# A change to a kernel

A Trainium2 kernel in raw Bass. Each change is traced through the code before it is run; then its result is given, and at the end why.

## The inputs

From the reference program:

~~~python
D_MODEL = 1024
BATCH = 1
SEQ = 512
DEPTH = 1
N_META = 16
POOL_WIDTH = D_MODEL // 2
POOL_WINDOWS = (2, 4, 8, 16)
POOL_GROUP = POOL_WIDTH // len(POOL_WINDOWS)
N_HEADS = 8
HEAD_DIM = 64
ATTN_WIDTH = N_HEADS * HEAD_DIM
Q_BLOCK = 128
RMS_EPS = 1e-6
IN_SIZES = (POOL_WIDTH, POOL_WIDTH, ATTN_WIDTH, ATTN_WIDTH, ATTN_WIDTH, ATTN_WIDTH, N_HEADS, D_MODEL, D_MODEL)
N_IN = 2 * POOL_WIDTH + 4 * ATTN_WIDTH + N_HEADS + 2 * D_MODEL
CHUNK = 64
TOKEN_BLOCK = 128
EPS = 1e-6
SB_HEADS = 8
SB_HEAD_DIM = 64
SB_WIDTH = SB_HEADS * SB_HEAD_DIM
MLA_HEADS = 8
MLA_NOPE_DIM = 64
MLA_ROPE_DIM = 32
MLA_QK_DIM = MLA_NOPE_DIM + MLA_ROPE_DIM
MLA_V_DIM = 64
MLA_Q_RANK = 384
MLA_KV_RANK = 256
MLA_WIDTH = MLA_HEADS * MLA_V_DIM
ROPE_THETA = 10000.0
MIX_WIDTH = SB_WIDTH + MLA_WIDTH
IN_SPLITS = (SB_WIDTH, 2 * SB_WIDTH, 3 * SB_WIDTH,
             3 * SB_WIDTH + MLA_Q_RANK,
             3 * SB_WIDTH + MLA_Q_RANK + MLA_KV_RANK)
PEER_HEADS = 8
PEER_N_KEYS = 128
def setup_inputs(seed=0):
    out = dict(first_inputs(seed))
    for name, value in second_inputs(seed + 1).items():
        if name != "x":
            out[name + "_2"] = value
    return out
def setup_inputs(seed=0):
    import zlib
    import numpy as np
    out = dict(_drawn_inputs(seed))
    spreads = {}
    factors = {'norm_g': 5.179,
     'attn_norm_2': 2.85,
     'cq_norm_2': 5.763,
     'ckv_norm_2': 3.749,
     'q_norm_2': 5.486,
     'k_norm_2': 6.265,
     'sb_out_norm_2': 5.436,
     'mla_out_norm_2': 5.411,
     'ffn_norm_2': 8.0,
     'peer_w_q_2': 5.318,
     'peer_sub_keys_2': 5.292,
     'peer_u_2': 5.856,
     'peer_v_2': 5.298}
    for name, (base, spread) in spreads.items():
        noise = np.random.default_rng([zlib.crc32(name.encode()), seed]).standard_normal(out[name].shape)
        drawn = base * np.exp(spread * noise) if base else spread * noise
        out[name] = __import__('jax').numpy.asarray(drawn.astype(out[name].dtype))
    for name, factor in factors.items():
        out[name] = (out[name] * factor).astype(out[name].dtype)
    return out
~~~

## The kernel

This version passes the check below. Parts that the changes do not touch are left out, as marked.

~~~python
from contextlib import ExitStack
import numpy as np
import concourse.bass as bass
from concourse import mybir
ALU = mybir.AluOpType
ACT = mybir.ActivationFunctionType
F32 = mybir.dt.float32
BF16 = mybir.dt.bfloat16
U32 = mybir.dt.uint32
I32 = mybir.dt.int32
AX = mybir.AxisListType.X
P = 128
D = 1024
T = 512
NT = T // P
META = 16
L = META + T
KC = D // P
H = 8
# ... lines 20 to 27 left out
NK = 128
TOPK = 16
# ... lines 30 to 33 left out
TP3 = float(np.float32(TWO_PI - TP1 - TP2))
MAGIC = 1.5 * 2**23
G = 2
TG = NT // G
W = TG * P
# ... lines 39 to 49 stand in the diff
        def sb(name, shape, dt=F32):
            return ctx.enter_context(nc.sbuf_tensor("sb_" + name, shape, dt))
        def sem(name):
            return ctx.enter_context(nc.semaphore(name))
        ident = sb("ident", [P, P])
        identb = sb("identb", [P, P], BF16)
        masks = sb("masks", [P, 3, P], BF16)
        ones = sb("ones", [P, 1])
# ... lines 58 to 61 left out
        qk_gain = sb("qk_gain", [P, 2, QK])
        stat = sb("stat", [P, 128])
        rstat = sb("rstat", [P, TG, 2, 2 * H])
        newton = sb("newton", [P, 2, 2 * H])
        pstat = sb("pstat", [P, 2, NT * H])
        negc = sb("negc", [H, L])
        freq = sb("freq", [P, ROPE // 2])
        trig = sb("trig", [P, 2, NT, ROPE // 2])
# ... lines 70 to 76 stand in the diff
        idx = sb("idx", [P, NT, H * TOPK], U32)
        soft = sb("soft", [P, NT, H * TOPK])
        coef = sb("coef", [P, NT, H * TOPK])
        wring = sb("wring", [P, SLOTS, SW])
        AW = nc.sbuf_bytes_remaining // 4 - 16
        arena = sb("arena", [P, AW])
        psum = ctx.enter_context(nc.psum_tensor("ps", [P, 8, 512], F32))
        def cut(at, *shape):
            n = int(np.prod(shape))
            assert at + n <= AW, (at, n, AW)
            v = arena[:, at:at + n]
            if len(shape) == 2:
                v = v.rearrange("p (a b) -> p a b", a=shape[0])
            elif len(shape) == 3:
                v = v.rearrange("p (a b c) -> p a b c", a=shape[0], b=shape[1])
            return v
        at = 0
        x1 = cut(at, TG, D); at += TG * D
        xn = cut(at, TG, D); at += TG * D
        keys_at = at
        sk, mk, sv, mv, mk_at = [], [], [], [], []
        for g in range(G):
            sk.append(cut(at, CH, W)); at += CH * W
            mk_at.append(at)
            mk.append(cut(at, H, W)); at += H * W
            sv.append(cut(at, TG, T)); at += TG * T
            mv.append(cut(at, TG, T)); at += TG * T
        first_at = keys_at + (at - keys_at) // 2
        kT = cut(first_at, CH, L)
# ... lines 106 to 111 stand in the diff
        cand = cut(at, 256)
        cand2 = cut(at + 256, 256)
        onehot = cut(at, 2, TOPK, TOPK); at += 512
        tops = cut(at, 2, TOPK); at += 2 * TOPK
        best = cut(at, TOPK); at += TOPK
# ... lines 117 to 122 left out
        tb = at
# ... lines 124 to 131 left out
        layer_end = gates_at + 2 * KC * W + 2 * L + 10 * P
# ... lines 133 to 150 left out
        rsq = [[cut(tb + KC * W + CH * W, 2, H, QK), cut(mk_at[g] + 2 * W, 2, H, QK)] for g in range(G)]
        Pb2 = cut(scratch, 2, T)
        PT2 = cut(scratch + 2 * T, 2, 4, P)
        soft_z = cut(scratch + 4 * T, 2, T)
        relu_z = cut(scratch + 6 * T, T)
        osq = cut(scratch + 7 * T, 2, 2, P)
        njunk = cut(scratch + 4 * T, D)
        xnT = cut(scratch + 8 * T, KC, P)
# ... lines 159 to 173 stand in the diff
        x_in = sem("x_in"); gain_in = sem("gain_in"); small_in = sem("small_in"); xres_in = sem("xres_in")
        grow_in = sem("grow_in"); consts = sem("consts"); pool_chain = sem("pool_chain")
        dense_done = sem("dense_done"); act_evac = sem("act_evac"); dve_evac = sem("dve_evac")
        act_chain = sem("act_chain"); dve_chain = sem("dve_chain")
        ss_done = sem("ss_done"); norm_rms = sem("norm_rms"); xn_done = sem("xn_done")
        tanh_done = sem("tanh_done"); pooled = sem("pooled"); decay_x = sem("decay_x")
        decay_ln = sem("decay_ln"); decay_done = sem("decay_done")
        s_done = sem("s_done"); max_done = sem("max_done"); exp_done = sem("exp_done")
        norm_done = sem("norm_done"); pT_done = sem("pT_done"); pT_copied = sem("pT_copied")
        pv_done = sem("pv_done"); y_done = sem("y_done"); merged_done = sem("merged_done")
        x1_done = sem("x1_done"); x1_ss = sem("x1_ss"); x1_rms = sem("x1_rms"); xn2_done = sem("xn2_done")
        rope_arg = sem("rope_arg"); trig_done = sem("trig_done")
        lat_ss = sem("lat_ss"); lat_rms = sem("lat_rms"); lat_norm = sem("lat_norm")
        row_sq = sem("row_sq"); rows_squared = sem("rows_squared"); row_rms = sem("row_rms")
        rope_done = sem("rope_done")
        osq_done = sem("osq_done"); og_done = sem("og_done"); oss_done = sem("oss_done")
        oms_done = sem("oms_done"); out_rms = sem("out_rms")
        s2_done = [sem("sb_scores"), sem("ml_scores")]; exp2_done = [sem("sb_exp"), sem("ml_exp")]
        ml_max = sem("ml_max"); ml_norm = sem("ml_norm")
        pT2_done = [sem("sb_pT"), sem("ml_pT")]; pT2_copied = [sem("sb_pT_copied"), sem("ml_pT_copied")]
        pv2_done = sem("pv2_done")
        z_abs = sem("z_abs"); sp_done = sem("sp_done"); zr_done = sem("zr_done")
        wo_done = sem("wo_done"); x2_added = sem("x2_added"); x2_sent = sem("x2_sent"); x2_back = sem("x2_back")
        p_ss = sem("p_ss"); p_rms = sem("p_rms"); p_xn = sem("p_xn"); prep_mm = sem("prep_mm")
        prep_evac = sem("prep_evac"); soft_in = sem("soft_in"); soft_exp = sem("soft_exp")
        idx_ready = sem("idx_ready"); top_done = sem("top_done")
        landed = [sem(f"gathered{i}") for i in range(NB)]
# ... lines 201 to 206 stand in the diff
            plan.append((bank, by))
        turn = [0]
        def ring(tag, by):
            group(tag, turn[0] % 8, by)
            turn[0] += 1
        evac_sem = {"A": act_evac, "V": dve_evac}
        def evac_count(tag):
            n = index[tag]
            by = plan[n][1]
            return evac_sem[by], sum(b == by for _, b in plan[:n + 1])
        def wait_evac(eng, tag):
            s, n = evac_count(tag)
            eng.wait_ge(s, n)
        def wait_group(eng, tag):
            eng.wait_ge(dense_done, index[tag] + 1)
        def bank(tag):
            return psum[:, plan[index[tag]][0], :]
        def wait_bank(pe, tag):
            n = index[tag]
            before = [m for m in range(n) if plan[m][0] == plan[n][0]]
            if before:
                by = plan[before[-1]][1]
                pe.wait_ge(evac_sem[by], sum(b == by for _, b in plan[:before[-1] + 1]))
# ... lines 230 to 295 left out
        PREP = [("xT", 0), ("xT", 1), ("q", 0), ("q", 1), ("s", 0), ("q", 2), ("s", 1), ("q", 3), ("s", 2), ("s", 3)]
        NP = len(PREP)
# ... lines 298 to 304 left out
        units, where = [], {}
# ... lines 306 to 311 left out
        def dense(tag):
            return dense_done, index[tag] + 1
        for g in range(G):
# ... lines 315 to 329 left out
            weight(f"sk{g}", chunks(w_in2[:, 512:1024]), 4, dense(f"sk{g}1"))
            weight(f"sv{g}", chunks(w_in2[:, 1024:1536]), 4, dense(f"sv{g}1"))
            if g == 0:
                weight("subk", a["peer_sub_keys_2"][0].rearrange("c h n d -> n (c h) d"), 16, dense("skT3"))
            for t in range(TG * g, TG * g + TG):
                for kind in range(2):
                    weight(f"wo{kind}{t}", chunks(a["w_o_2"][0][512 * kind:512 * kind + 512]), 2,
                           (wo_done, 4 * t + 3 + kind))
# ... lines 338 to 343 stand in the diff
            return wring[:, n % SLOTS, 0:c * w].rearrange("p (c w) -> p c w", c=c)
        def wk(name, k):
            n, k0 = [(n, k0) for n, k0, hi in where[name] if k0 <= k < hi][0]
            return slot(n)[:, k - k0, :]
        def wait_weight(pe, name, k):
            for n, k0, _ in where[name]:
                if k == k0:
                    pe.wait_ge(w_landed[n % SLOTS], 16 * (n // SLOTS + 1))
        ATT = [(i, h) for i in range(NT) for h in range(H)]
        NA = TG * H
        def wo_bank(i, n):
            return (7, 4, 5, 6)[n] if i % TG == TG - 1 else 7
        def scores_of(t):
            if t % TG == 0:
# ... lines 358 to 364 stand in the diff
            if i < NT - 1:
# ... lines 366 to 403 stand in the diff
            for n, (src, _) in enumerate(units):
                if n >= SLOTS:
                    sp.wait_ge(*units[n - SLOTS][1])
# ... lines 407 to 415 stand in the diff
                sp.wait_ge(acc_read, t + 1)
                sp.dma_start(out[0, t * P:(t + 1) * P, :], ostage[:]).then_inc(out_sent, 16)
            sp.wait_ge(out_sent, 16 * NT)
        @block.gpsimd
        def _(gp):
            count = [0]
            def link(ins):
                count[0] += 1
                ins.then_inc(pool_chain, 1)
                gp.wait_ge(pool_chain, count[0])
# ... lines 426 to 432 left out
            link(nc.gpsimd.memset(ident[:], 0.0))
            for m in (ident, identb):
                nc.gpsimd.affine_select(out=m[:], in_=m[:], compare_op=ALU.not_equal, fill=1.0, base=0,
                                        pattern=[[-1, P]], channel_multiplier=1)
            nc.gpsimd.affine_select(out=eye8[:], in_=eye8[:], compare_op=ALU.not_equal, fill=1.0, base=0,
                                    pattern=[[-1, H]], channel_multiplier=1)
# ... lines 439 to 445 stand in the diff
            def column(at, n, src):
                gp.dma_start(gains[:, at:at + n], src.rearrange("(c p) -> p c", p=P),
                             allow_slow_non_contiguous=True).then_inc(small_in, 16)
            gp.dma_start(f_w[:], chunks(w_in[:, F:F + H]), allow_slow_non_contiguous=True).then_inc(small_in, 16)
            gp.dma_start(gains[0:H, 40:41], a["b_forget"].rearrange("a h -> h a"),
                         allow_slow_non_contiguous=True).then_inc(small_in, 16)
            gp.dma_start(poolw[:], a["pool_w"][0].rearrange("g c d -> c g d")).then_inc(small_in, 16)
            column(GP, 4, a["pool_scale"][0])
            gp.dma_start(gain_row[:], a["final_norm_g"].partition_broadcast(P)).then_inc(small_in, 16)
# ... lines 455 to 457 left out
            column(GSB, 4, a["sb_out_norm_2"][0])
            column(GML, 4, a["mla_out_norm_2"][0])
            gp.dma_start(posi[:], a["positions_2"].rearrange("a (t p) -> p (a t)", p=P),
                         allow_slow_non_contiguous=True).then_inc(small_in, 16)
# ... lines 462 to 488 stand in the diff
        def _(act):
            done = [0]
            count = [0]
            def link(ins):
                count[0] += 1
                ins.then_inc(act_chain, 1)
                act.wait_ge(act_chain, count[0])
# ... lines 496 to 565 left out
            def first_attention(g):
                def copy_pT(n):
# ... lines 568 to 574 left out
                    nc.scalar.copy(PT[0:META, n % 2, 4, :], meta_ps(n, i)).then_inc(pT_copied, 1)
# ... lines 576 to 616 left out
            def second_dense(g):
# ... lines 618 to 622 left out
                for t in range(TG):
# ... lines 624 to 630 left out
                    act.sem_inc(act_evac, 1)
# ... lines 632 to 637 left out
                    act.sem_inc(act_evac, 1)
# ... lines 639 to 685 left out
            def evac_prep(t, n):
                kind, j = PREP[n]
                act.wait_ge(prep_mm, NP * t + n + 1)
# ... lines 689 to 700 left out
                nc.scalar.copy(dst, src).then_inc(prep_evac, 1)
# ... lines 702 to 704 left out
            def expert_norm(i):
                act.wait_ge(x2_added, 4 * i + 4)
# ... lines 707 to 712 left out
            def second_attention(g):
                first, end = NA * g, NA * g + NA
                def copy_pT2(p, kind):
                    i = ATT[p][0]
                    act.wait_ge(pT2_done[kind], p + 1)
                    if p:
                        act.wait_ge(pv2_done, p)
# ... lines 720 to 722 left out
                def softplus(p):
                    w = (ATT[p][0] + 1) * P
                    b = soft_z[:, p % 2, 0:w]
                    act.wait_ge(s2_done[0], p + 1)
                    if p >= 2:
                        act.wait_ge(zr_done, p - 1)
                    nc.scalar.activation(b, psum[:, p % 2, 0:w], ACT.Abs).then_inc(z_abs, 1)
# ... lines 730 to 732 left out
                def squares(q):
                    act.wait_ge(pv2_done, 2 * q + 2)
# ... lines 735 to 769 left out
                if g + 1 < G:
                    act.wait_ge(s2_done[0], end)
                    act.wait_ge(s2_done[1], end)
                    act.wait_ge(wo_done, 4 * i)
# ... lines 774 to 791 left out
            def gelu(k0, k1):
                t = k0 // H
                act.wait_ge(u_used, k1 * TOPK)
                cols = slice((k0 % H) * TOPK, (k0 % H + k1 - k0) * TOPK)
                nc.scalar.activation(coef[:, t, cols], coef[:, t, cols], ACT.Gelu).then_inc(gelu_done, k1 - k0)
# ... lines 797 to 807 left out
            def diagonals(k):
                t, c = divmod(k, H)
                act.wait_ge(coef_done, k + 1)
                for j in range(TOPK):
                    if on_vector(k, j):
                        continue
                    n, s = v_at[k, j], c * TOPK + j
                    if n >= 4:
# ... lines 816 to 829 stand in the diff
                            gelu(k, k + 1)
                            k += 1
        @block.vector
        def _(dve):
            done = [0]
            count = [0]
            def link(ins):
                count[0] += 1
                ins.then_inc(dve_chain, 1)
                dve.wait_ge(dve_chain, count[0])
# ... lines 840 to 843 left out
            def refine(r, total, n=1):
                rows_, w = r.shape
# ... lines 846 to 853 left out
            def prep_top(k):
                t, h = divmod(k, H)
                dve.wait_ge(prep_evac, NP * t + PREP.index(("s", h // 2)) + 1)
# ... lines 857 to 885 left out
                nc.vector.tensor_tensor(soft[:, t, cols], best[:], best[:, 0:1].to_broadcast([P, TOPK]),
                                        ALU.subtract).then_inc(soft_in, 1)
                nc.vector.tensor_scalar(posab[:, 0, :], posn[:], 4, None, ALU.logical_shift_right)
                link(nc.vector.tensor_scalar(posab[:, 1, :], posn[:], TOPK - 1, None, ALU.bitwise_and))
                link(nc.vector.tensor_copy(posf2[:], posab[:]))
                yield
# ... lines 892 to 898 stand in the diff
                                                   .to_broadcast([P, TOPK, TOPK]), ALU.mult)
                link(last)
                yield
                link(nc.vector.tensor_reduce(idxf[:, 0:2, :].rearrange("p a b -> p (a b)"),
                                             onehot.rearrange("p a b c -> p (a b) c"), AX, ALU.add))
                link(nc.vector.scalar_tensor_tensor(idxf[:, 2, :], idxf[:, 0, :], float(NK), idxf[:, 1, :], ALU.mult,
                                                    ALU.add))
                nc.vector.tensor_copy(idx[:, t, cols], idxf[:, 2, :]).then_inc(idx_ready, 1)
                topped[0] += 1
                yield
            def dots(k):
                t, c = divmod(k, H)
                for j in range(TOPK):
# ... lines 912 to 918 stand in the diff
            def weigh(k):
                t, c = divmod(k, H)
                cols = slice(c * TOPK, (c + 1) * TOPK)
                dve.wait_ge(soft_exp, k + 1)
                link(nc.vector.reciprocal(pstat[:, 1, k:k + 1], pstat[:, 0, k:k + 1]))
                dve.wait_ge(gelu_done, k + 1)
                nc.vector.scalar_tensor_tensor(coef[:, t, cols], coef[:, t, cols], pstat[:, 1, k:k + 1],
                                               soft[:, t, cols], ALU.mult, ALU.mult).then_inc(coef_done, 1)
            def rows_of_tile(t):
                return x2r[:, t, :] if t < TG else x1[:, t % TG, :]
            def added(k):
                t, c = divmod(k, H)
                for j in range(TOPK):
                    if not on_vector(k, j):
                        continue
                    n = place["v", k] + j
                    s = c * TOPK + j
                    dve.wait_ge(coef_done, k + 1)
# ... lines 937 to 956 stand in the diff
                        while k % H >= routed[k // H]:
                            yield
                        yield from prep_top(k)
                yield from tops_of(*range(H))
                yield from dots(0)
                for k in range(1, 1 + H // 2):
                    yield from tops_of(H + 2 * k - 2, H + 2 * k - 1)
# ... lines 964 to 990 stand in the diff
                    next(stream, None)
            def first_norm(g):
                dve.wait_ge(x_in, 16 * (TG + 1) if g == 0 else 16 * (2 * TG + 1))
                dve.wait_ge(norm_rms, 1 if g == 0 else 3)
# ... lines 995 to 1003 left out
            def first_dense(g):
# ... lines 1005 to 1041 left out
                dve.sem_inc(decay_x, 1)
                wait_evac(dve, f"u{g}1")
                if g == 0:
                    wait_evac(dve, "um")
                    link(nc.vector.tensor_copy(utail[:], uT[:, :, W:LG]))
                    dve.sem_inc(pooled, 1)
                dve.wait_ge(pooled, (CH + 1) * g + 1)
                for c in range(CH):
# ... lines 1050 to 1059 left out
                    dve.sem_inc(pooled, 1)
# ... lines 1061 to 1070 left out
                else:
                    nc.vector.tensor_tensor_scan(negc[:, LG:L], lf[0:H, 1, META:LG], lf[0:H, 0, META:LG],
                                                 negc[:, LG - 1:LG], ALU.add, ALU.subtract).then_inc(decay_done, 1)
# ... lines 1074 to 1087 left out
            def first_attention(g):
# ... lines 1089 to 1095 left out
                def gated(n):
# ... lines 1097 to 1099 left out
                    nc.vector.tensor_tensor(cols, psum[:, 6, 0:P], cols, ALU.mult).then_inc(y_done, 1)
# ... lines 1101 to 1120 left out
            def first_output(g):
                for c in range(4):
# ... lines 1123 to 1131 left out
                    nc.vector.tensor_tensor(z[0], z[0], z[1], ALU.add).then_inc(merged_done, 1)
# ... lines 1133 to 1146 left out
                for t in range(TG):
# ... lines 1148 to 1154 left out
                    dve.sem_inc(x1_done, 1)
# ... lines 1156 to 1170 left out
            def angles():
# ... lines 1172 to 1190 left out
                dve.sem_inc(rope_arg, 1)
            def second_dense(g):
# ... lines 1193 to 1224 left out
                for t in range(TG):
# ... lines 1226 to 1228 left out
                    for j in range(2):
# ... lines 1230 to 1244 left out
                        dve.sem_inc(rope_done, 1)
                        side(2)
            def second_attention(g):
# ... lines 1248 to 1256 left out
                def mean_squares(i):
                    dve.wait_ge(oss_done, CH * (i + 1))
                    nc.vector.tensor_reduce(stat[:, 80:82], psum[:, 6, 2 * P:2 * P + 2 * CH]
                                            .rearrange("p (a b) -> p a b", a=2), AX, ALU.add).then_inc(oms_done, 1)
                def combine(i, n):
# ... lines 1262 to 1265 left out
                    dve.wait_ge(wo_done, 4 * i + n + 1)
                    if kind:
                        dve.wait_ge(x2_added, 4 * i + n)
                    cols = x1[:, i % TG, 512 * e:512 * e + 512]
                    nc.vector.scalar_tensor_tensor(cols, psum[:, wo_bank(i, n), :], stat[:, 82 + kind:83 + kind],
                                                   cols, ALU.mult, ALU.add).then_inc(x2_added, 1)
# ... lines 1272 to 1277 left out
                def latent_max(p):
                    w = (ATT[p][0] + 1) * P
                    dve.wait_ge(s2_done[1], p + 1)
# ... lines 1281 to 1350 left out
        def _(pe):
            def mm(o, l, r, start, stop):
                return nc.tensor.matmul(o, l, r, start=start, stop=stop)
            def finished(ins):
                ins.then_inc(dense_done, 1)
            def first_dense(g):
                if g == 0:
                    pe.wait_ge(consts, 1)
                else:
                    pe.wait_ge(pT2_copied[0], NA * g)
                    pe.wait_ge(pT2_copied[1], NA * g)
                    pe.wait_ge(oms_done, TG * g)
                    pe.wait_ge(x2_added, 4 * TG * g)
                    pe.wait_ge(prep_evac, NP * TG * g)
# ... lines 1365 to 1438 left out
            def first_attention(g):
                first, end = NA * g, NA * g + NA
                for by in "AV":
                    pe.wait_ge(evac_sem[by], sum(b == by for _, b in plan[:before_attention[g]]))
# ... lines 1443 to 1616 left out
            def second_attention(g):
                first, end = NA * g, NA * g + NA
                def scores2(p):
# ... lines 1620 to 1624 left out
                    for kind in range(2):
# ... lines 1626 to 1632 left out
                        mm(o[:, i * P:(i + 1) * P], identb[:], masks[:, 1 + kind, :], False, True)\
                            .then_inc(s2_done[kind], 1)
# ... lines 1635 to 1644 left out
                def values2(p):
# ... lines 1646 to 1657 left out
                    last.then_inc(pv2_done, 1)
# ... lines 1659 to 1665 left out
                def project(i, n):
                    e, kind = divmod(n, 2)
                    if i % TG < TG - 1:
                        if n:
                            pe.wait_ge(x2_added, 4 * i + n)
                    elif n == 0:
                        pe.wait_ge(x2_added, 4 * i)
                        pe.wait_ge(prep_evac, NP * i)
# ... lines 1674 to 1683 left out
                    last.then_inc(wo_done, 1)
                def prepare(t, n):
                    kind, j = PREP[n]
                    base = NP * t
                    if t % TG < TG - 1:
                        if n:
                            pe.wait_ge(prep_evac, base + n)
                        else:
                            pe.wait_ge(x2_added, 4 * t + 4)
                    elif n >= 4:
                        pe.wait_ge(prep_evac, base + n - 3)
# ... lines 1695 to 1703 left out
                    elif kind == "q":
                        pe.wait_ge(prep_evac, base + 2)
# ... lines 1706 to 1711 left out
                    else:
                        pe.wait_ge(prep_evac, base + PREP.index(("q", j)) + 1)
                        for c in range(4):
                            h, half = divmod(4 * j + c, 2)
                            last = mm(o[:, c * P:(c + 1) * P], pq[:, j % 2, c, :], skT[:, H * half + h, :], True, True)
                    last.then_inc(prep_mm, 1)
# ... lines 1718 to 1739 left out
                for n in range(NP):
                    prepare(i, n)
            for g in range(G):
                first_dense(g)
                first_attention(g)
                first_output(g)
# ... lines 1746 to 1751 stand in the diff
                for j in range(TOPK):
# ... lines 1753 to 1773 stand in the diff
    from concourse import mybir as _mybir
    from concourse.bass_utils import run_bass_kernel_spmd as _run
    nc = _bacc.Bacc("TRN2", target_bir_lowering=False, num_devices=1)
    arrays, aps = {}, {}
# ... lines 1778 to 1784 left out
~~~

## The check

Each version is built for the chip and then run in the instruction-level simulator with its race detector on. The run must end, and the outputs must be finite and agree with the reference within bounds. A version can fail by a data race, a semaphore race, a deadlock, NaN or inf, wrong values, a read of memory that it has not written, or a refusal by the build. The simulator fills memory that was never written with NaN and refuses most reads of bytes that still belong to an earlier tile. The race detector takes semaphore waits and drains, with what follows from them, as order. Queue order serves between TensorE's matmuls and transposes, except in the row-tile case below; on another engine it does not order a compute instruction's write after an earlier compute instruction's read, whatever the distance. It also counts as data races, when nothing orders them, two engines on one PSUM bank and 32-partition quadrant, reads included; two matmuls from different row tiles of one tiling mode into one bank and quadrant; and two Pool instructions in which different Q7 cores both read or both write the same 16 partitions, the cores being counted from each operand's start partition. A wait on an engine's compute instruction covers its earlier compute instructions. Most reads of SBUF or PSUM bytes last written under another tensor's name are refused, padding included.

## Change 1, to the kernel above

~~~diff
--- before.py
+++ after.py
@@ -39,11 +39,13 @@
 LG = META + W
 SLOTS = 5
 SW = 2048
+UNITS = 129
 EARLY_BUFS = 6
 EARLY_CHUNKS = 16
-LEAD = 3
 LAG = 2
-SHARED = 3
+HALF = NK // 2
+PICK = 8
+BUILDS = TG * P // PICK
 def build(nc, a, out):
     ctx = ExitStack()
     with ctx:
@@ -70,7 +72,7 @@
         angle = sb("angle", [P, 2, NT * ROPE // 2])
         posi = sb("posi", [P, NT], I32)
         posf = sb("posf", [P, NT])
-        iota = sb("iota", [P, TOPK])
+        iota = sb("iota", [P, NK])
         utail = sb("utail", [P, CH, META])
         poolw = sb("poolw", [P, CH, P])
         f_w = sb("f_w", [P, KC, H])
@@ -106,6 +108,7 @@
         vtok = cut(first_at + CH * L, NT, T)
         vmeta = cut(first_at + CH * L + NT * T, T)
         assert CH * L + NT * T + T <= at - first_at
+        skT_at = at
         skT = cut(at, 2 * H, P); at += 2 * H * P
         sc = cut(at, 2 * H, P); at += 2 * H * P
         spare2 = cut(at, 2, P); at += 2 * P
@@ -159,15 +162,28 @@
         pq = cut(scratch + 8 * T + KC * P, 2, 4, P)
         assert max(scratch + 8 * T + KC * P + 8 * P, rows_at + 4 * H * QK + 2 * H * ROPE) <= layer_end
         early = [cut(layer_end + n * D, D) for n in range(EARLY_BUFS)]
-        diag = cut(tb, 4, P)
-        ostage = cut(tb + 4 * P, D)
-        x2r = cut(tb + 4 * P + D, TG, D)
-        late_at = tb + 4 * P + 3 * D
+        diag = poolw
+        dense_w = cut(tb, HALF, TG, P)
+        after = tb + HALF * TG * P
+        pick_a = cut(after, 2, PICK, HALF)
+        rank_t = cut(after + 2 * PICK * HALF, 3 * TG, P)
+        pick_j = [cut(skT_at + n * PICK * P, PICK, P) for n in range(2)]
+        rank = cut(layer_end, 2, TG * H * TOPK)
+        rank_u = cut(layer_end + 2 * TG * H * TOPK, 2, TG * H * TOPK).bitcast(U32)
+        x2r = cut(tb, TG, D)
+        ostage = cut(tb + TG * D, D)
+        last_scores = (UNITS - 5) % SLOTS
         gathered = list(early)
-        FIRST_KEYS = len(gathered)
-        gathered += [cut(keys_at + n * D, D) for n in range((2 * (first_at - keys_at)) // D)]
-        FIRST_LAYER = len(gathered)
-        gathered += [cut(late_at + n * D, D) for n in range((layer_end - late_at) // D)]
+        KEYS = range(len(gathered), len(gathered) + 2 * (first_at - keys_at) // D)
+        gathered += [cut(keys_at + n * D, D) for n in range(len(KEYS))]
+        RING = range(len(gathered), len(gathered) + (SLOTS - 1) * SW // D)
+        for n in range(SLOTS):
+            if n != last_scores:
+                gathered += [wring[:, n, e * D:(e + 1) * D] for e in range(SW // D)]
+        SCORES = range(len(gathered), len(gathered) + SW // D)
+        gathered += [wring[:, last_scores, e * D:(e + 1) * D] for e in range(SW // D)]
+        OVER = range(len(gathered), len(gathered) + (HALF * TG * P) // D - TG - 1)
+        gathered += [cut(tb + (TG + 1 + n) * D, D) for n in range(len(OVER))]
         NB = len(gathered)
         GN, GP, GA2, GC, GKV, GSB, GML = 0, 8, 12, 20, 23, 25, 29
         w_landed = [sem(f"w_landed{i}") for i in range(SLOTS)]
@@ -201,6 +217,9 @@
         u_used = sem("u_used"); v_used = sem("v_used"); vector_used = sem("vector_used"); gelu_done = sem("gelu_done")
         coef_done = sem("coef_done"); diag_done = sem("diag_done"); acc_done = sem("acc_done")
         acc_read = sem("acc_read"); out_sent = sem("out_sent")
+        rank_ready = sem("rank_ready"); rank_mm = sem("rank_mm"); rank_copied = sem("rank_copied")
+        pick_done = sem("pick_done"); pick_used = sem("pick_used"); spread_done = sem("spread_done")
+        d_used = sem("d_used")
         plan, index = [], {}
         def group(tag, bank, by):
             index[tag] = len(plan)
@@ -338,6 +357,7 @@
                 for j in range(4):
                     weight(f"pq{j}{t}", chunks(a["peer_w_q_2"][0][:, 512 * j:512 * j + 512]), 4,
                            (prep_mm, NP * t + PREP.index(("q", j)) + 1))
+        assert len(units) == UNITS
         def slot(n):
             src = units[n][0]
             c, w = src.shape[1], src.shape[2]
@@ -358,7 +378,10 @@
                 return sc
             if t < TG:
                 return x1.rearrange("p a b -> p (a b)").rearrange("p (a b) -> p a b", b=P)
-            return wring[:, (len(units) - 5) % SLOTS, :].rearrange("p (a b) -> p a b", b=P)
+            return wring[:, last_scores, :].rearrange("p (a b) -> p a b", b=P)
+        def sums_of(t):
+            b = (0, 2, 6, 4)[t]
+            return psum[:, b:b + 2, :]
         def prep_ps(t, n):
             return psum[:, (0, 2, 1, 3)[n % 4] if t % TG == TG - 1 else 7, :]
         def meta_ps(n, i):
@@ -366,38 +389,70 @@
                 return psum[0:META, 4 + n % 2, 3 * P:4 * P]
             return psum[0:META, 2 * (n % 2) + 1, P:2 * P]
         CHUNKS = NT * H
-        SEQ = [("u", k) for k in range(EARLY_CHUNKS)] + [("v", k) for k in range(LEAD)]
-        v_next = LEAD
-        for m in range(EARLY_CHUNKS, CHUNKS):
-            SEQ.append(("u", m))
-            for _ in range(2):
-                if v_next <= m - LAG:
-                    SEQ.append(("v", v_next))
-                    v_next += 1
-        SEQ += [("v", k) for k in range(v_next, CHUNKS)]
-        assert sorted(SEQ) == sorted((kind, k) for kind in "uv" for k in range(CHUNKS))
-        GATHERS = len(SEQ) * TOPK
+        EARLY = [("u", k) for k in range(EARLY_CHUNKS)]
+        SEQ = [("u", 16), ("u", 17)]
+        tiles = iter(range(NK))
+        def stream(n):
+            return [("d", next(tiles)) for _ in range(n)]
+        for m in range(18, 23):
+            SEQ += stream(12) + [("u", m)]
+        SEQ += stream(4) + [("b", 0), ("u", 23), ("v", 16), ("v", 17)]
+        for m in range(24, 29):
+            SEQ += [("u", m)] + stream(12) + [("v", m - 6)]
+        SEQ += [("v", 23), ("u", 29)] + stream(4) + [("v", k) for k in range(24, 27)]
+        SEQ += [("u", 30), ("v", 27), ("v", 28), ("u", 31), ("v", 29), ("v", 30), ("v", 31)]
+        WITH_BUILD = (16, 17)
+        order_of_dmas, place = [], {}
+        for kind, k in EARLY + SEQ:
+            place[kind, k] = len(order_of_dmas)
+            order_of_dmas += [(kind, k, j) for j in range({"u": TOPK, "v": TOPK, "d": 1, "b": 0}[kind])]
+        GATHERS = len(order_of_dmas)
+        assert GATHERS == CHUNKS * TOPK + (CHUNKS - EARLY_CHUNKS) * TOPK + NK
         LATE = EARLY_CHUNKS * TOPK
-        place = {item: n * TOPK for n, item in enumerate(SEQ)}
+        OPEN = place["d", NK - 1] + 1
         def on_vector(k, j):
-            return k >= EARLY_CHUNKS and j % (2 if k >= CHUNKS - SHARED else 4) == 1
+            return k not in WITH_BUILD and j % 2 == 1
         v_at, taken = {}, {False: 0, True: 0}
-        for k in range(CHUNKS):
+        for k in range(EARLY_CHUNKS, CHUNKS):
             for j in range(TOPK):
                 v_at[k, j] = taken[on_vector(k, j)]
                 taken[on_vector(k, j)] += 1
+        first_ring = list(KEYS) + list(RING)
+        second_ring = list(OVER) + list(SCORES) + first_ring
         def buf(n):
-            return n % EARLY_BUFS if n < LATE else (n - LATE) % NB
-        turns, count_of, had, seen = [], {}, {}, {}
+            if n < LATE:
+                return n % EARLY_BUFS
+            if n < OPEN:
+                return first_ring[(n - LATE) % len(first_ring)]
+            return second_ring[(n - OPEN) % len(second_ring)]
+        uses, count_of, had, seen = {}, {}, {}, {}
         for n in range(GATHERS):
             b = buf(n)
             had[n] = seen.get(b)
-            count_of[n] = 16 * (sum(x == b for x in turns) + 1)
-            turns.append(b)
+            uses[b] = uses.get(b, 0) + 1
+            count_of[n] = 16 * uses[b]
             seen[b] = n
-        def gather_of(n):
-            kind, k = SEQ[n // TOPK]
-            return kind, k, n % TOPK
+        def wait_buffer(eng, n):
+            b = buf(n)
+            if had[n] is not None:
+                kind, k, j = order_of_dmas[had[n]]
+                if kind == "u":
+                    eng.wait_ge(u_used, TOPK * k + j + 1)
+                elif kind == "d":
+                    eng.wait_ge(d_used, k + 1)
+                else:
+                    eng.wait_ge(vector_used if on_vector(k, j) else v_used, v_at[k, j] + 1)
+            elif b in KEYS:
+                eng.wait_ge(s2_done[0], NA * G)
+                eng.wait_ge(s2_done[1], NA * G)
+                eng.wait_ge(pv2_done, NA * G)
+            elif b in RING:
+                eng.wait_ge(prep_mm, NP * NT)
+            elif b in SCORES:
+                eng.wait_ge(prep_mm, NP * NT)
+                eng.wait_ge(idx_ready, CHUNKS)
+            elif b in OVER:
+                eng.wait_ge(d_used, NK)
         block = ctx.enter_context(nc.Block())
         @block.sync
         def _(sp):
@@ -407,9 +462,14 @@
                 if n == 2:
                     sp.wait_ge(x_in, 16 * (TG + 1))
                 sp.dma_start(slot(n), src).then_inc(w_landed[n % SLOTS], 16)
+            table = a["peer_v_2"][0]
+            for n in range(LATE, GATHERS):
+                kind, i, _ = order_of_dmas[n]
+                if kind == "d":
+                    wait_buffer(sp, n)
+                    sp.dma_start(gathered[buf(n)], table[i * P:(i + 1) * P, :]).then_inc(landed[buf(n)], 16)
             sp.wait_ge(x2_sent, 16 * TG)
-            sp.wait_ge(wo_done, 4 * NT)
-            sp.wait_ge(prep_evac, NP * NT)
+            sp.wait_ge(d_used, NK)
             for t in range(TG):
                 sp.dma_start(x2r[:, t, :], out[0, t * P:(t + 1) * P, :]).then_inc(x2_back, 16)
             for t in range(NT):
@@ -439,7 +499,7 @@
             for m in range(2):
                 nc.gpsimd.affine_select(out=masks[:, m, :], in_=masks[:, m, :], compare_op=ALU.is_ge, fill=NEG,
                                         base=-m, pattern=[[-1, P]], channel_multiplier=1)
-            nc.gpsimd.iota(iota[:], [[1, TOPK]], base=0, channel_multiplier=0,
+            nc.gpsimd.iota(iota[:], [[1, NK]], base=0, channel_multiplier=0,
                            allow_small_or_imprecise_dtypes=True)
             link(nc.gpsimd.memset(masks[0:64, 2, 64:P], NEG))
             gp.sem_inc(consts, 1)
@@ -462,27 +522,16 @@
             gp.dma_start(qk_gain[:, 0, :], a["q_norm_2"][0].partition_broadcast(P)).then_inc(small_in, 16)
             gp.dma_start(qk_gain[:, 1, :], a["k_norm_2"][0].partition_broadcast(P)).then_inc(small_in, 16)
             for n in range(GATHERS):
-                kind, k, j = gather_of(n)
+                kind, k, j = order_of_dmas[n]
+                if kind == "d":
+                    continue
                 if kind == "u" and j == 0:
                     gp.wait_ge(idx_ready, k + 1)
-                if n == LATE + FIRST_KEYS:
-                    gp.wait_ge(s2_done[0], NA * G)
-                    gp.wait_ge(s2_done[1], NA * G)
-                    gp.wait_ge(pv2_done, NA * G)
-                if n == LATE + FIRST_LAYER:
-                    gp.wait_ge(wo_done, 4 * NT)
-                    gp.wait_ge(x2_added, 4 * NT)
-                    gp.wait_ge(prep_evac, NP * NT)
-                if had[n] is not None:
-                    was, wk_, wj = gather_of(had[n])
-                    if was == "u":
-                        gp.wait_ge(u_used, TOPK * wk_ + wj + 1)
-                    else:
-                        gp.wait_ge(vector_used if on_vector(wk_, wj) else v_used, v_at[wk_, wj] + 1)
+                wait_buffer(gp, n)
                 table = a["peer_u_2" if kind == "u" else "peer_v_2"][0]
-                t, s = k // H, (k % H) * TOPK + j
-                nc.gpsimd.indirect_dma_start(gathered[buf(n)][:], None, table,
-                                             bass.IndirectOffsetOnAxis(ap=idx[:, t, s:s + 1], axis=0))\
+                t, at_ = k // H, (k % H) * TOPK + j
+                nc.gpsimd.indirect_dma_start(gathered[buf(n)], None, table,
+                                             bass.IndirectOffsetOnAxis(ap=idx[:, t, at_:at_ + 1], axis=0))\
                     .then_inc(landed[buf(n)], 16)
         SMALL = 16 * 13
         @block.scalar
@@ -816,14 +865,37 @@
                         act.wait_ge(v_used, n - 3)
                     nc.scalar.activation(diag[:, n % 4, :], ident[:], ACT.Copy, scale=coef[:, t, s:s + 1])\
                         .then_inc(diag_done, 1)
+                    yield
+            def spread(b):
+                half, q = divmod(b, BUILDS)
+                t, at_ = divmod(q * PICK, P)
+                act.wait_ge(pick_used, b + 1)
+                if half and q == 0:
+                    act.wait_ge(d_used, HALF)
+                nc.scalar.copy(dense_w[:, :, t, at_:at_ + PICK],
+                               psum[:, 4 + b % 2, :].rearrange("p (s i) -> p i s", s=PICK)).then_inc(spread_done, 1)
+            act.wait_ge(rank_mm, 1)
+            nc.scalar.copy(rank_t[:, 0:2 * TG, :], psum[:, 4, :].rearrange("p (a b) -> p a b", b=P))\
+                .then_inc(rank_copied, 1)
+            act.wait_ge(rank_mm, 2)
+            nc.scalar.copy(rank_t[:, 2 * TG:3 * TG, :], psum[:, 5, 0:TG * P].rearrange("p (a b) -> p a b", b=P))\
+                .then_inc(rank_copied, 1)
+            for b in range(BUILDS):
+                spread(b)
             k = TG * H
-            for kind, m in SEQ[EARLY_CHUNKS:]:
-                if kind == "v":
+            for kind, m in SEQ:
+                if kind == "b":
+                    between = [diagonals(m_) for m_ in WITH_BUILD]
+                    for b in range(BUILDS):
+                        next(between[0 if b < TOPK else 1])
+                        spread(BUILDS + b)
+                elif kind == "v" and m not in WITH_BUILD:
                     if m == CHUNKS - LAG:
                         exp_soft(CHUNKS - 1)
                         gelu(CHUNKS - 1, CHUNKS)
-                    diagonals(m)
-                else:
+                    for _ in diagonals(m):
+                        pass
+                elif kind == "u":
                     for _ in range(2):
                         if k < m:
                             exp_soft(k)
@@ -892,7 +964,7 @@
                 for half in range(2):
                     last = nc.vector.tensor_tensor(onehot[:, half], posf2[:, half, :].unsqueeze(2)
                                                    .to_broadcast([P, TOPK, TOPK]),
-                                                   iota[:].unsqueeze(1).to_broadcast([P, TOPK, TOPK]), ALU.is_equal)
+                                                   iota[:, 0:TOPK].unsqueeze(1).to_broadcast([P, TOPK, TOPK]), ALU.is_equal)
                 link(last)
                 for half in range(2):
                     last = nc.vector.tensor_tensor(onehot[:, half], onehot[:, half], topif[:, half, :].unsqueeze(1)
@@ -912,7 +984,7 @@
                     n = place["u", k] + j
                     s = c * TOPK + j
                     dve.wait_ge(landed[buf(n)], count_of[n])
-                    nc.vector.tensor_tensor_reduce(out=gathered[buf(n)][:], in0=gathered[buf(n)][:],
+                    nc.vector.tensor_tensor_reduce(out=gathered[buf(n)], in0=gathered[buf(n)],
                                                    in1=xn[:, t % TG, :], scale=1.0, scalar=0.0, op0=ALU.mult,
                                                    op1=ALU.add, accum_out=coef[:, t, s:s + 1]).then_inc(u_used, 1)
                     yield
@@ -937,20 +1009,20 @@
                     dve.wait_ge(landed[buf(n)], count_of[n])
                     if v_at[k, j]:
                         dve.wait_ge(vector_used, v_at[k, j])
-                    nc.vector.scalar_tensor_tensor(rows_of_tile(t), gathered[buf(n)][:], coef[:, t, s:s + 1],
+                    nc.vector.scalar_tensor_tensor(rows_of_tile(t), gathered[buf(n)], coef[:, t, s:s + 1],
                                                    rows_of_tile(t), ALU.mult, ALU.add).then_inc(vector_used, 1)
             def finish(t):
                 dve.wait_ge(acc_done, t + 1)
                 if t < TG:
                     dve.wait_ge(x2_back, 16 * TG)
-                mine = sum(on_vector(k, j) for k in range(H * t + H) for j in range(TOPK))
-                if mine:
+                mine = sum(on_vector(k, j) for k in range(EARLY_CHUNKS, H * t + H) for j in range(TOPK))
+                if t >= TG:
                     dve.wait_ge(vector_used, mine)
                 if t:
                     dve.wait_ge(out_sent, 16 * t)
                 rows_of = rows_of_tile(t)
-                nc.vector.tensor_tensor(ostage[:], rows_of, psum[:, 4 + 2 * (t % 2):6 + 2 * (t % 2), :]
-                                        .rearrange("p a b -> p (a b)"), ALU.add).then_inc(acc_read, 1)
+                nc.vector.tensor_tensor(ostage[:], rows_of, sums_of(t).rearrange("p a b -> p (a b)"),
+                                        ALU.add).then_inc(acc_read, 1)
             def experts():
                 def tops_of(*ks):
                     for k in ks:
@@ -964,27 +1036,61 @@
                     yield from dots(k)
                 for k in range(1 + H // 2, 2 * H):
                     yield from dots(k)
+                split()
                 early_over[0] = True
                 yield from tops_of(*range(2 * H, 2 * H + 6))
                 while not dense_over[0]:
                     yield
-                finished_tiles = 0
-                k_w = 2 * H
-                for kind, k in SEQ[EARLY_CHUNKS:]:
+                k_top, k_w = 2 * H + 6, 2 * H
+                for kind, k in SEQ:
                     if kind == "u":
-                        if k + 6 < CHUNKS:
-                            yield from tops_of(k + 6)
-                        yield from dots(k)
+                        if k == 17:
+                            rows_ = dots(k)
+                            for b in range(BUILDS):
+                                picks(b)
+                                if b % 2:
+                                    next(rows_)
+                        elif k != 23:
+                            if k > 17:
+                                for _ in range(2):
+                                    if k_top < CHUNKS:
+                                        yield from tops_of(k_top)
+                                        k_top += 1
+                            yield from dots(k)
                         while k_w <= (CHUNKS - 1 if k == CHUNKS - 1 else k - LAG):
                             weigh(k_w)
                             k_w += 1
-                        continue
-                    added(k)
-                    if k % H == 4 and k > H:
-                        finish(finished_tiles)
-                        finished_tiles += 1
-                for t in range(finished_tiles, NT):
-                    finish(t)
+                    elif kind == "b":
+                        rows_ = dots(23)
+                        for b in range(BUILDS, 2 * BUILDS):
+                            picks(b)
+                            if b % 2:
+                                next(rows_)
+                    elif kind == "v" and k not in WITH_BUILD:
+                        added(k)
+                        if k in (26, 27, 28):
+                            finish(k - 26)
+                finish(NT - 1)
+            def split():
+                both = idx[:, 0:TG, :].rearrange("p a b -> p (a b)")
+                nc.vector.tensor_scalar(rank_u[:, 0, :], both, 7, None, ALU.logical_shift_right)
+                link(nc.vector.tensor_scalar(rank_u[:, 1, :], both, NK - 1, None, ALU.bitwise_and))
+                nc.vector.tensor_copy(rank[:], rank_u[:]).then_inc(rank_ready, 1)
+            def picks(b):
+                half, q = divmod(b, BUILDS)
+                t, at_ = divmod(q * PICK, P)
+                if b < 2:
+                    dve.wait_ge(rank_copied, 2)
+                else:
+                    dve.wait_ge(pick_used, b - 1)
+                nc.vector.tensor_tensor(pick_j[b % 2], rank_t[:, TG + t, at_:at_ + PICK].unsqueeze(2)
+                                        .to_broadcast([P, PICK, NK]),
+                                        iota[:].unsqueeze(1).to_broadcast([P, PICK, NK]), ALU.is_equal)
+                for n in range(PICK):
+                    last = nc.vector.tensor_scalar(pick_a[:, b % 2, n, :], iota[:, HALF * half:HALF * (half + 1)],
+                                                   rank_t[:, t, at_ + n:at_ + n + 1],
+                                                   rank_t[:, 2 * TG + t, at_ + n:at_ + n + 1], ALU.is_equal, ALU.mult)
+                last.then_inc(pick_done, 1)
             stream = experts()
             def side(n):
                 for _ in range(n):
@@ -1746,6 +1852,41 @@
                 second_dense(g)
                 second_attention(g)
             pe.wait_ge(x2_added, 4 * NT)
+            def ranks():
+                pe.wait_ge(rank_ready, 1)
+                for n in range(2 * TG):
+                    last = nc.tensor.transpose(psum[:, 4, n * P:(n + 1) * P],
+                                               rank[:, n // TG, (n % TG) * P:(n % TG + 1) * P], ident[:])
+                last.then_inc(rank_mm, 1)
+                pe.wait_ge(coef_done, TG * H)
+                for t in range(TG):
+                    last = nc.tensor.transpose(psum[:, 5, t * P:(t + 1) * P], coef[:, t, :], ident[:])
+                last.then_inc(rank_mm, 1)
+            def build(b):
+                pe.wait_ge(pick_done, b + 1)
+                if b < 2:
+                    pe.wait_ge(rank_copied, 2)
+                else:
+                    pe.wait_ge(spread_done, b - 1)
+                for n in range(PICK):
+                    last = mm(psum[:, 4 + b % 2, n * HALF:(n + 1) * HALF], pick_j[b % 2][:, n, :],
+                              pick_a[:, b % 2, n, :], True, True)
+                last.then_inc(pick_used, 1)
+            def dense(i):
+                if i % HALF == 0:
+                    pe.wait_ge(spread_done, BUILDS * (i // HALF + 1))
+                if i == 0:
+                    pe.wait_ge(prep_evac, NP * NT)
+                n = place["d", i]
+                pe.wait_ge(landed[buf(n)], count_of[n])
+                for t in range(TG):
+                    for e in range(2):
+                        last = mm(sums_of(t)[:, e, :], dense_w[:, i % HALF, t, :],
+                                  gathered[buf(n)][:, 512 * e:512 * e + 512], i == 0, i == NK - 1)
+                last.then_inc(d_used, 1)
+                if i == NK - 1:
+                    pe.wait_ge(d_used, NK)
+                    pe.sem_inc(acc_done, TG)
             def weighted(k):
                 t, c = divmod(k, H)
                 last_row = max(r for r in range(H * TOPK) if not on_vector(H * t + r // TOPK, r % TOPK))
@@ -1753,21 +1894,34 @@
                     if on_vector(k, j):
                         continue
                     n = place["v", k] + j
-                    s = c * TOPK + j
+                    row = c * TOPK + j
                     m = v_at[k, j]
-                    if s == 0 and t >= 2:
-                        pe.wait_ge(acc_read, t - 1)
+                    if row == 0 and t == NT - 1:
+                        pe.wait_ge(spread_done, 2 * BUILDS)
                     pe.wait_ge(diag_done, m + 1)
                     pe.wait_ge(landed[buf(n)], count_of[n])
                     for e in range(2):
-                        last = mm(psum[:, 4 + 2 * (t % 2) + e, :], diag[:, m % 4, :],
-                                  gathered[buf(n)][:, 512 * e:512 * e + 512], s == 0, s == last_row)
+                        last = mm(sums_of(t)[:, e, :], diag[:, m % 4, :],
+                                  gathered[buf(n)][:, 512 * e:512 * e + 512], row == 0, row == last_row)
                     last.then_inc(v_used, 1)
-                    if s == last_row:
+                    if row == last_row:
                         pe.wait_ge(v_used, m + 1)
                         pe.sem_inc(acc_done, 1)
-            for k in range(CHUNKS):
-                weighted(k)
+                    yield
+            ranks()
+            for b in range(BUILDS):
+                build(b)
+            for kind, k in SEQ:
+                if kind == "d":
+                    dense(k)
+                elif kind == "b":
+                    between = [weighted(k_) for k_ in WITH_BUILD]
+                    for b in range(BUILDS):
+                        build(BUILDS + b)
+                        next(between[0 if b < TOPK else 1])
+                elif kind == "v" and k not in WITH_BUILD:
+                    for _ in weighted(k):
+                        pass
 def kernel(**inputs):
     import numpy as _np
     import concourse.bacc as _bacc
~~~

### Trace

1. Hunks in order.
   - Constants: `UNITS`, `HALF`=64, `PICK`=8, `BUILDS`=2*128/8=32. `iota` widens to 128.
   - Arena: `dense_w` at `tb` (16384 words), `pick_a`, `rank_t`, `pick_j` over `skT`, `rank`/`rank_u` over `early[0]`, `x2r`/`ostage` over `dense_w`, `diag` = `poolw`. Gather buffers are split into KEYS, RING, SCORES and OVER.
   - Semaphores `rank_*`, `pick_*`, `spread_done`, `d_used`. `sums_of` gives banks 0-1, 2-3, 6-7, 4-5.
   - Schedule: `EARLY`, `SEQ` with kinds u, v, d, b; `buf`, `had`, `wait_buffer`.
   - Sync queue loads the d tiles. Pool gathers u and v.
   - ACT: rank copies, `spread`, `diagonals` as a generator. DVE: `split`, `picks`, new order. PE: `ranks`, `build`, `dense`, `weighted` as a generator.

2. Scores slot: `last_scores` = (129-5)%5 = 4. Unit 124 sits in slot 4 and units 125..128 in slots 0..3, so the tile-3 scores keep slot 4. RING takes slots 0..3 after `prep_mm` reaches NP*NT, which follows the last weight read on PE. SCORES also waits for `idx_ready` 32. The tops run to 21 before `SEQ`, then two per u from 18 to 22 reach 31, so that count is reachable.

3. `pick_j` lies on `skT` (2*8*128 = 2048 words, both). DVE first writes it after `rank_copied` 2, which follows `rank_mm`, which follows PE's last `prepare` reads. That wait closes the access. `diag` on `poolw` is written by ACT after `rank_mm` as well, long after PE read the pool weights, under the same tensor name.

4. `rank` and `rank_u` fill exactly the 1024 words of `early[0]`. Later rings never include the early buffers. `dense_w` may cover them, since `layer_end` is not compared with it. `spread` writes only after `pick_used`, which follows `rank_copied` 2, so PE has read `rank` by then.
   Does `split` overwrite `early[0]` too soon on DVE? The last dot in buffer 0 is gather 252. Gathers 253..255 follow, and their `landed` waits imply only dots up to 249. No printed wait covers 252 before the first `tensor_scalar` writes `rank_u`. Interleaved `link` calls of the main DVE flow may cover it, but the lines that drive `early_over` are left out. This remains a possible race.

5. The end of the space sum (`rank_t` against `AW`) cannot be formed from printed lines.

6. `ranks`: four transposes to bank 4, two to bank 5. ACT reads bank 4 after `rank_mm` 1, bank 5 after 2; PE builds wait for `rank_copied` 2. The fp32 operands match `ident`. Banks stay separate.

7. First build, b=0..31: DVE `picks(b)` waits for `pick_used` b-1; PE `build(b)` waits for `pick_done` b+1 and `spread_done` b-1; ACT `spread(b)` waits for `pick_used` b+1. For b=2: `picks(2)` needs build 0, build 2 needs spread 0. For b=31: `picks(31)` needs build 29. It flows. DVE does one dot of u17 after each odd b, and PE consumes no gather during this phase, so nothing crosses.

8. Positions, counted from LATE. u16: 0..15, u17: 16..31. Five rounds of 12 d plus 16 u fill 32..171, u22 being 156..171. Then d60..d63: 172..175, u23: 176..191, v16: 192..207, v17: 208..223.
   Ring length: a keys group holds CH*W + H*W + 2*TG*T. With CH=4 (512 columns in 128-row chunks; its own line is left out) that is 1024+2048+2048 = 5120. Two groups give 10240 words, so KEYS has 10 buffers. RING has 4*2048/1024 = 8. `first_ring` has 18. All positions here precede `OPEN`, so each item takes the buffer of the item 18 before.

9. A middle trip: u18 starts at 44. Item 50 needs position 32 = d0, which needs 32 spreads. DVE finishes all 32 picks during u17, so d0 is consumed. This round closes.

10. Second build, at ("b",0). PE runs `build(BUILDS + b)` and then `next(between[...])`, which consumes v16 j=b for b<16. DVE runs `picks(b)` for b=32.., with `if b % 2: next(rows_)`, so u23 row j' is dotted after `picks(33+2j')`. Can v16 land at PE's pace?
    v16 row j is at 192+j; its predecessor is 174+j. Rows 0 and 1 replace d62 and d63, already used. Row j>=2 replaces u23 row j-2, and Pool waits through `eng.wait_ge(u_used, TOPK * k + j + 1)`. That dot comes after `picks(29+2j)`, which waits for `pick_used` 28+2j.
    When PE stands at v16 row j, it has issued builds 0..32+j, so `pick_used` is at most 33+j.
    - j=2: needs `picks(33)`, `pick_used` 32; PE gave 35. Flows.
    - j=5: needs `picks(39)`, `pick_used` 38; PE gave 38. Flows, with nothing to spare.
    - j=6: needs u23 row 4, after `picks(41)`, `pick_used` 40; PE gave 39 (builds 0..38).

11. Can anything break that cycle? PE sits at `pe.wait_ge(landed[buf(n)], count_of[n])` for v16 row 6, before `build(39)`. Pool sits at `u_used` 16*23+5 = 373; DVE has dotted u23 rows 0..3, giving 372. DVE sits in `picks(41)` at `dve.wait_ge(pick_used, 40)`. `pick_used` is incremented only by `build`, and `u_used` only by DVE dots. ACT finishes `spread(38)`, makes the row-7 diagonal (`v_used` 4 is met) and then waits for `pick_used` 40. The sync queue's next tile, d64, is in buffer order behind later items and increments nothing that they wait for. The cycle is closed on every schedule.

12. Remaining places: acc sums for tiles 0 and 1 in banks 0-3 start after `prep_evac` NP*NT; `acc_done` gets TG after `d_used` 128; `ostage` and `x2r` follow that. There are 60+4+60+4 = 128 d tiles. These hold, but `acc_done` and what follows it are never reached.

13. Weighing: the possible overlap in step 4 depends on left-out lines, while the cycle of steps 10 and 11 follows from printed counts and needs no timing. The forecast is a hang in the second build: PE waits for v16 row 6, Pool for u23 row 4, DVE for build 39.

Verdict before the run: it deadlocks (chance of passing: 4 in 100).

### Result

The version failed with a data race.

~~~text
RaceCondition: Single-core race (core 0)
WRITE(sb_arena) without proper synchronization with prior op WRITE(sb_arena) which is DVE instruction #1633, but this WRITE is only synchronized with DVE instructions through #1629.
Prior Instruction I-8341 : DVE TENSOR_TENSOR_REDUCE wait:S[gathered0]>=688 out=[dt.float32@sb_arena_set+31120:[[37856, 128], [1, 1024]], dt.float32@sb_coef_set+252:[[512, 128], [1, 1]]] in=[dt.float32@sb_arena_set+31120:[[37856, 128], [1, 1024]], dt.float32@sb_arena_set+3072:[[37856, 128], [1, 1024]], 0, 1] isa_opcode=174 verify=True op_name=TENSOR_TENSOR_REDUCE rd1_en=True subdim=0 shape=CustomDveShape.TTSS imm2=0.0 row=1 perf_max=0 stateful=False 
Current Instruction I-8348 : DVE TensorScalarPtr out=[dt.uint32@sb_arena_set+31632:[[37856, 128], [1, 256]]] in=[dt.uint32@sb_idx_set:[[512, 128], [1, 256]], 7] op0=AluOpType.logical_shift_right reverse0=False op1=AluOpType.bypass reverse1=False apply_transpose=False is_tensor_scalar_addr=False is_scalar_tensor_tensor=False is_tensor_tensor_scan=False negate_second_output=False 
~~~

## Trying a fix

Step 4 found the race: TENSOR_TENSOR_REDUCE on `gathered0` is gather 252, and `split` writes `rank_u` unordered after it; `split` must wait for all 256 early dots. Steps 10 and 11 hold a cycle behind it: u23 rows must be dotted earlier.

~~~diff
--- before.py
+++ after.py
@@ -1065,5 +1065,5 @@
                         for b in range(BUILDS, 2 * BUILDS):
                             picks(b)
-                            if b % 2:
+                            if b < BUILDS + TOPK:
                                 next(rows_)
                     elif kind == "v" and k not in WITH_BUILD:
@@ -1073,4 +1073,5 @@
                 finish(NT - 1)
             def split():
+                dve.wait_ge(u_used, EARLY_CHUNKS * TOPK)
                 both = idx[:, 0:TG, :].rearrange("p a b -> p (a b)")
                 nc.vector.tensor_scalar(rank_u[:, 0, :], both, 7, None, ALU.logical_shift_right)
~~~

The wait for `u_used` 256 covers every early dot, including those under `pick_a`. In the second build, u23 row r now follows `picks(32+r)`. Row j of v16 then needs `pick_used` 29+j, and PE has given 33+j, so that cycle opens. All 16 rows are still dotted. The later rings and counts seem to flow; the remaining risk is a hidden race in left-out lines or in the new region over `tb`. Chance of passing: 66 in 100.

The patched version stopped with an error in the simulator.

~~~text
RuntimeError: Attempt to update semaphore #199 gathered20 but it's being used by a software dma
~~~

### A second try, on top of the first

The first race is gone and another fault that it hid now shows; the run stops before testing the opened cycle. The message says that semaphore #199, `gathered20`, serves a software DMA and is updated by something else. Tile d0 has position 32 from LATE, and 32 % 18 = 14 gives `first_ring[14]`, which is buffer 20. Pool's gathers increment `landed[20]`, and the change's `sp.dma_start(...).then_inc(landed[buf(n)], 16)` increments it from the sync queue. A repair must keep the two kinds apart for every tile. The `w_landed` semaphores already belong to the sync queue, so tile i can count as unit UNITS + i there, with at most SLOTS tiles in flight, and no new semaphore is needed. `count_of` must then leave the tiles out.

~~~diff
--- before.py
+++ after.py
@@ -430,5 +430,5 @@
             b = buf(n)
             had[n] = seen.get(b)
-            uses[b] = uses.get(b, 0) + 1
+            uses[b] = uses.get(b, 0) + (order_of_dmas[n][0] != "d")
             count_of[n] = 16 * uses[b]
             seen[b] = n
@@ -468,5 +468,10 @@
                 if kind == "d":
                     wait_buffer(sp, n)
-                    sp.dma_start(gathered[buf(n)], table[i * P:(i + 1) * P, :]).then_inc(landed[buf(n)], 16)
+                    if i < SLOTS:
+                        sp.wait_ge(prep_mm, NP * NT)
+                    else:
+                        sp.wait_ge(d_used, i - SLOTS + 1)
+                    sp.dma_start(gathered[buf(n)], table[i * P:(i + 1) * P, :])\
+                        .then_inc(w_landed[(UNITS + i) % SLOTS], 16)
             sp.wait_ge(x2_sent, 16 * TG)
             sp.wait_ge(d_used, NK)
@@ -1880,5 +1885,5 @@
                     pe.wait_ge(prep_evac, NP * NT)
                 n = place["d", i]
-                pe.wait_ge(landed[buf(n)], count_of[n])
+                pe.wait_ge(w_landed[(UNITS + i) % SLOTS], 16 * ((UNITS + i) // SLOTS + 1))
                 for t in range(TG):
                     for e in range(2):
~~~

Each `landed` semaphore is now raised by Pool alone and each `w_landed` by sync alone. Tile i waits until tile i - 5 is used, or until `prep_mm` shows the weights read, so no counted wait can be met by a later load. PE uses tiles in order, so that wait closes no cycle. Later stages, such as the second ring and the reuse of `dense_w`, have not yet run and may hide a race. Chance of passing: 70 in 100.

The patched version passed the check.

The pass confirms that the race and the shared semaphore are cured. It bears out the opened cycle of steps 10 and 11, though no run met that hang or tested its hunk alone, and the patched version was not run on a chip. The second patch gives up overlap: at most `SLOTS` = 5 tiles are in flight, where `first_ring`, with the runs of tiles in `SEQ`, allowed up to 12: no 18 positions in a row hold more than 12 tiles.

## Why change 1 failed

Two rules decide the case. From the check: on DVE only waits and drains, and what follows from them, count as order, so the `link` after the second `tensor_scalar` comes too late for the first. Before the change DVE laid no scratch over `early[0]`; apart from each dot's own output in place, only Pool's gathers rewrote it, after a wait for the buffer's previous use.

From the second run: a semaphore that a software DMA uses may not be updated by another source. Before the change only Pool's gathers incremented the `landed` semaphores. In the change each load into a buffer still waits for that buffer's previous use, so the run shows a refused update and not a wrong count; it does not show what a chip would do with the shared semaphore.

On a chip this pair is very likely harmless. The VectorE page of the Trainium skill reports that one intervening DVE op removed the stale read between neighbours (measured for read-after-write, not write-after-write), and three 1024-element dots stand between here.

The trace in hindsight. Step 4 found the exact pair, 252 against `rank_u`, then set it aside because interleaved `link` calls "may cover it". Step 13 ranked it below the hang. The printed lines held no wait between `yield from dots(k)` and `split()`, and `split()` runs before the second build, so an uncovered race there is met first. An order that no printed line supplies should not have been credited when the two faults were ranked.

The hang of steps 10 and 11 recounts correctly, but no run reached it: the first stopped at the race, and the second at a d tile's load, before the second build.

Step 1 noted that the sync queue loads the d tiles and Pool gathers u and v, yet no step asked which queues increment `landed[buf(n)]`. The second run shows that this sharing alone fails, and tile d0 meets it before the second build.

To carry over. When scratch data is laid over a buffer that the same non-TensorE engine read or wrote earlier, at whatever distance, find the wait or drain that covers the last such access. A landed wait on a later buffer covers, of that engine's own earlier compute, only what the DMA's queue had waited for by then, with what follows from those waits. When a second queue starts to load into shared buffers, also check who increments each completion semaphore: one that Pool's software DMAs use cannot also be raised by the sync queue's DMAs.
